# A change to a kernel

A Trainium2 kernel in Tile for eight cores. Each change is traced through the code before it is run; then its result is given, and at the end why.

## The inputs

From the reference program:

~~~python
D_MODEL = 2048
BATCH = 1
SEQ = 512
DEPTH = 1
GRID_W = 64
CTX_LEN = 256
EPS = 1e-6
NEG_INF = -1e30
CONV_CH = D_MODEL // 4
CONV_K = 31
NA_HEADS = 16
NA_HD = D_MODEL // 32
NA_DIM = NA_HEADS * NA_HD
NA_KH_MAX = 8
NA_KW = 16
NA_QB = 16
NA_KB = 32
HG_HEADS = 4
HG_DK = D_MODEL // 16
HG_DV = HG_DK
HG_DIM = HG_HEADS * HG_DK
HG_CHUNK = 64
MIX_DIM = CONV_CH + NA_DIM + HG_DIM
OFF_NA = 2 * CONV_CH
OFF_HG = OFF_NA + 3 * NA_DIM
IN_DIM = OFF_HG + 5 * HG_DIM
N_GROUPS = 4
EXP_PER_GROUP = 8
N_EXPERTS = N_GROUPS * EXP_PER_GROUP
TOP_K = 2
D_EXPERT = D_MODEL // 4
MOE_BLOCK = 128
kernel_name = "hybrid_conv_natten_hgrn2_hmoe_dit"
_drawn_inputs = setup_float32
def setup_float32(seed: int = 0) -> dict:
    key = jax.random.key(0)
    ks = jax.random.split(key, 26)
    f32 = jnp.float32
    D = D_MODEL
    inv = D ** -0.5
    def nrm(k, shape, s):
        return jax.random.normal(k, shape, f32) * s
    return {
        "x": nrm(ks[0], (BATCH, SEQ, D), 1.0),
        "c": nrm(ks[1], (BATCH, D), 1.0),
        "ctx": nrm(ks[2], (BATCH, CTX_LEN, D), 1.0),
        "c_ctx": nrm(ks[3], (D,), 1.0),
        "w_ada": nrm(ks[4], (DEPTH, D, 6 * D), 0.5 * inv),
        "b_ada": nrm(ks[5], (DEPTH, 6 * D), 0.02),
        "g_mix": 1.0 + nrm(ks[6], (DEPTH, D), 0.02),
        "g_ffn": 1.0 + nrm(ks[7], (DEPTH, D), 0.02),
        "w_in": nrm(ks[8], (DEPTH, D, IN_DIM), inv),
        "conv_w": nrm(ks[9], (DEPTH, CONV_K, CONV_CH), CONV_K ** -0.5),
        "conv_b": nrm(ks[10], (DEPTH, CONV_CH), 0.02),
        "conv_ln_g": 1.0 + nrm(ks[11], (DEPTH, CONV_CH), 0.02),
        "conv_ln_b": nrm(ks[12], (DEPTH, CONV_CH), 0.02),
        "na_rpb": nrm(ks[13], (DEPTH, NA_HEADS, 2 * NA_KH_MAX - 1, 2 * NA_KW - 1), 0.1),
        "hgrn_lb": nrm(ks[14], (DEPTH, 2, HG_DIM), 0.5),
        "hgrn_norm_g": 1.0 + nrm(ks[15], (DEPTH, HG_DIM), 0.02),
        "w_out": nrm(ks[16], (DEPTH, MIX_DIM, D), MIX_DIM ** -0.5),
        "w_router_group": nrm(ks[17], (DEPTH, D, N_GROUPS), inv),
        "b_router_group": nrm(ks[18], (DEPTH, N_GROUPS), 0.01),
        "w_router_expert": nrm(ks[19], (DEPTH, D, N_EXPERTS), inv),
        "b_router_expert": nrm(ks[20], (DEPTH, N_EXPERTS), 0.01),
        "w_exp_gate": nrm(ks[21], (DEPTH, N_EXPERTS, D, D_EXPERT), inv),
        "w_exp_up": nrm(ks[22], (DEPTH, N_EXPERTS, D, D_EXPERT), inv),
        "w_exp_down": nrm(ks[23], (DEPTH, N_EXPERTS, D_EXPERT, D), D_EXPERT ** -0.5),
        "g_final": 1.0 + nrm(ks[24], (D,), 0.02),
    }
def setup_float32(seed=0):
    import zlib
    import numpy as np
    out = dict(_drawn_inputs(seed))
    spreads = {}
    factors = {'ctx': 2.679,
     'b_ada': 2.992,
     'g_mix': 8.0,
     'g_ffn': 4.912,
     'conv_b': 33.758,
     'conv_ln_g': 24.355,
     'conv_ln_b': 23.146,
     'na_rpb': 8.0,
     'hgrn_norm_g': 8.0,
     'b_router_group': 7.736,
     'b_router_expert': 8.0,
     'g_final': 8.318}
    for name, (base, spread) in spreads.items():
        noise = np.random.default_rng([zlib.crc32(name.encode()), seed]).standard_normal(out[name].shape)
        drawn = base * np.exp(spread * noise) if base else spread * noise
        out[name] = jnp.asarray(drawn.astype(out[name].dtype))
    for name, factor in factors.items():
        out[name] = (out[name] * factor).astype(out[name].dtype)
    return out
def setup_inputs():
    return {k: jnp.asarray(v).astype(jnp.bfloat16) for k, v in setup_float32(0).items()}
~~~

## The kernel

This version passes the check below. Parts that the changes do not touch are left out, as marked.

~~~python
import numpy as np
from concourse import bass, mybir
from concourse.replica_groups import (
    PhysicalAddress,
    get_dma_mask_from_physical,
    logical_to_physical_core_id,
)
from concourse.kernels.custom_comms.mesh import (
    tile_mesh_allgather_device,
    tile_mesh_alltoall_device,
)
BF = mybir.dt.bfloat16
F16 = mybir.dt.float16
# ... lines 14 to 18 left out
AX = mybir.AxisListType
GROUPS = [list(range(8))]
EPS = 1e-6
D = 2048
T = 512
L = 256
N = T + L
# ... lines 26 to 32 left out
def _const_table():
# ... lines 34 to 45 left out
    cc = np.arange(64)[None, :]
# ... lines 47 to 78 left out
def _body(tc, ins, outs):
    nc = tc.nc
    PE, V, S, G, SP = nc.tensor, nc.vector, nc.scalar, nc.gpsimd, nc.sync
    pidv = V.partition_id()
# ... lines 83 to 86 left out
    mod2_d = nc.dram_tensor("mod2_d", [8, 8, 128], F32)
# ... lines 88 to 90 left out
    x = ins["x"][0]
    ctx = ins["ctx"][0]
    w_in = ins["w_in"][0]
    out = outs[0][0]
# ... lines 95 to 100 stand in the diff
    turn = [0]
    def psb(shape, dt=F32):
        return pp.tile(shape, dt, name="b1", tag="b1")
    def psc(shape, dt=F32):
        return pp.tile(shape, dt, name="c1", tag="c1")
    def ps1(shape, dt=F32):
        turn[0] ^= 1
        return (psb if turn[0] else psc)(shape, dt)
    def ps2(shape, dt=F32):
        return pp2.tile(shape, dt, name="b2", tag="b2")
# ... lines 111 to 117 stand in the diff
    pid = SP.partition_id()
    bat = cp.tile([1, 6, 256], BF, name="bat")
    wada = ins["w_ada"][0].rearrange("(p k) f -> p k f", k=16)
# ... lines 121 to 130 left out
    SP.dma_start(out=bat[:], in_=ins["b_ada"][0:1, :].rearrange("a (s c) -> a s c", c=D)[:, :, bass.ds(pid * 256, 256)])
    ct = cp.tile([128, 1056], F32, name="ct")
    o0 = 0
    parts = {}
    for nm, w in (("id", 128), ("el", 128), ("ec", 128), ("tri", 128), ("sum2", 128), ("win", 64), ("iota", 96), ("j64", 64), ("i64", 64), ("j128", 128)):
        parts[nm] = ct[:, o0 : o0 + w]
        o0 += w
    idf = parts["id"]
    gm16 = cp.tile([16, 128], BF, name="gm16")
    SP.dma_start(out=gm16[:], in_=ins["g_mix"][0].rearrange("(k p) -> k p", p=128))
    dirt = cp.tile([128, 2], F32, name="dirt")
    SP.dma_start(out=dirt[:], in_=dirs_d[bass.ds(pid, 1), :, :].rearrange("a p c -> (a p) c"))
# ... lines 143 to 145 left out
        SP.dma_start(out=xt[i // 2][:, i % 2, :], in_=x[i * 128 : (i + 1) * 128, :])
    SP.dma_start(out=ct[:], in_=const_d[:])
# ... lines 148 to 156 left out
    def wload(dst, off, w):
        SP.dma_start(out=dst, in_=w_in_v[:, :, bass.ds(SP.snap(off), w)])
    W["hz"], W["hq"] = Whh[:, :, 0:128], Whh[:, :, 128:256]
    W["k"], W["q"] = Wkq[:, :, 0:128], Wkq[:, :, 128:256]
    mhalf = cp.tile([128, 8], F32, name="mhalf")
# ... lines 162 to 173 stand in the diff
    thc = wk.tile([128, 2, 16], F32, name="thc")
    S.activation(thc[:], cc16[:], AF.Tanh, scale=0.5)
    V.scalar_tensor_tensor(thc[:], thc[:], 1.0, cc16[:], ALU.add, ALU.mult)
    sc = cp.tile([128, 16, 2], F16, name="sc")
    V.tensor_scalar(sc[:].rearrange("p k v -> p v k"), thc[:], 0.5, None, ALU.mult)
    pa = psc([128, 4, 2])
    for h in range(2):
        for j in range(2):
            for kt in range(16):
                mm(pa[:, h * 2 + j, :], wa0[h][:, kt, j * 128 : j * 128 + 128], sc[:, kt, :], kt == 0, False)
            mm(pa[:, h * 2 + j, :], bat[:, h, j * 128 : j * 128 + 128], onesb[0:1, 0:2], False, True)
    m1 = cp.tile([128, 8], F32, name="m1")
    V.tensor_copy(m1[:], pa[:].rearrange("p a v -> p (a v)"))
    mc = cp.tile([128, 8, 8], F32, name="mc")
    tile_mesh_allgather_device(tc, mc[:], m1[:], "R p f -> S p R f", replica_groups=GROUPS)
    fence = cp.tile([1, 64], F32, name="fence")
    SP.dma_start(out=fence[:, 0:8], in_=mc[0:1, 0, :])
    Whv = E(1, [128, 16, 256])
    W["hi"], W["v"] = Whv[:, :, 0:128], Whv[:, :, 128:256]
    Wcc = E(0, [128, 16, 256])
    Wg = wk.tile([128, 16, 64], BF, name="Wg")
# ... lines 195 to 199 left out
        SP.dma_start(out=xt[2][:, i, :], in_=ctx[i * 128 : (i + 1) * 128, :])
# ... lines 201 to 206 left out
    zr = wk.tile([1, 128], BF, name="zr")
    G.memset(zr[:], 0.0)
# ... lines 209 to 224 stand in the diff
    for o in (0, 128):
        G.tensor_copy(Wcc[:, :, o + 64 : o + 128], Wcc[:, :, o : o + 64])
# ... lines 227 to 237 left out
    def stats(a, b):
# ... lines 239 to 241 left out
        for i in range(a, b):
            dg = wk.tile([128, 128], F32, name="dg", tag="dg", bufs=2)
# ... lines 244 to 266 left out
    def prep(kt, v):
        t0, n = ((0, 4), (4, 2))[v]
        px = ppx.tile([128, n * 128], BF, name="px", tag="px")
# ... lines 270 to 274 left out
    def bcol(nm, n=1):
        pb = psc([128, 2])
        for kt in range(16):
# ... lines 278 to 283 left out
        for kt in range(16):
# ... lines 285 to 287 left out
    zs = wk.tile([128, N], F32, name="zs")
    def hz_post(pt, a, b, o, bz):
        zf = wk.tile([128, T], F32, name="zf", tag="f512", bufs=2)
        w = b - a
# ... lines 292 to 299 stand in the diff
        V.tensor_tensor(kf[:, 0:w], pt[:], rbc[:, a:b], ALU.mult)
        S.activation(kh[:, a:b], kf[:, 0:w], AF.Identity, bias=bk)
        V.scalar_tensor_tensor(kl[:, a:b], kf[:, 0:w], bk, kh[:, a:b], ALU.add, ALU.subtract)
    bz = bcol("hz", 2)
    pt, pg, pa = psb([128, T]), psb([128, T]), psc([128, T])
    for kt in range(16):
# ... lines 306 to 315 left out
    gf = wk.tile([128, T], F32, name="gf", tag="f512", bufs=2)
    V.tensor_tensor(gf[:], pg[:], rbc[:, 0:T], ALU.mult)
    sg2 = wk.tile([128, T], F32, name="sg2", tag="sg")
    S.activation(sg2[:], gf[:], AF.Tanh, scale=0.5, bias=bgh[:])
# ... lines 320 to 326 stand in the diff
    squares(4, 6)
    stats(4, 6)
    ylc = E(8, [128, 16, 256], F16)
    for kt in range(16):
        prep(kt, 1)
    ppx.release()
    pp2 = tc.alloc_tile_pool(name="ps2", bufs=2, space=bass.MemoryType.PSUM, reuse_waits="tile")
# ... lines 334 to 361 left out
    bb = wk.tile([128, N], F32, name="bb")
    V.tensor_tensor_scan(bb[:], rs1[:], lf[:], 0.0, ALU.mult, ALU.add)
    bv = bb[:].rearrange("p (c t) -> p c t", t=128)
# ... lines 365 to 377 stand in the diff
        mm(pb[:, 0:256], shs[:, kt, :], Whv[:, kt, :], kt == 0, kt == 15)
    for kt in range(16):
        mm(pb[:, 256:320], shs[:, kt, :], Wg[:, kt, :], kt == 0, kt == 15)
# ... lines 381 to 385 left out
    mm(pbl[:], parts["el"][0:2, :], br2[:], True, True)
    mm(pbc[:], parts["ec"][0:2, :], br2[:, 0:256], True, True)
# ... lines 388 to 394 stand in the diff
            for i in range(n):
                a = (t0 + i) * 128
                for kt in range(16):
# ... lines 398 to 402 left out
    UR = kp.tile([128, 2, 8, 256], F32, name="UR", tag="UR")
    U, Rv = UR[:, 0, :, :], UR[:, 1, :, :]
    G.memset(U[0:64, :, 128:256], 0.0)
    pt = psb([128, 4, 64])
    for i in range(4):
        for kt in range(16):
            for lo in range(2):
                mm(pt[:, i, :], yv(lo, kt, i * 128, i * 128 + 128), Wg[:, kt, :], kt == 0 and lo == 0, kt == 15 and lo == 1)
    for i in range(4):
        for hh in range(2):
            sl = slice(hh * 64, hh * 64 + 64)
            V.scalar_tensor_tensor(U[64:128, 2 * i + hh, 192:256], pt[sl, i, :], rst[sl, i : i + 1], bias_l[sl, 256:320], ALU.mult, ALU.add)
    drt = PE.snap(pidt % 2)
# ... lines 416 to 423 stand in the diff
        for i in range(n):
# ... lines 425 to 431 stand in the diff
    G.tensor_copy(q16[:], qs[:])
    G.tensor_copy(k16[:], ks[:, L:N])
    def level(lv):
        if lv == 0:
            XL, XR = k16, q16
        else:
# ... lines 438 to 446 left out
            X = wk.tile([128, T], F16, name="X", tag="X", bufs=2)
# ... lines 448 to 460 left out
    def w_out_load(kind, jj, slot):
        wo = ins["w_out"][0]
        t = E(slot, [128, 2, D])
        if kind in (0, 3):
            o = (0 if kind == 0 else 1536) + jj * 256
            SP.dma_start(out=t[:], in_=wo[o : o + 256, :].rearrange("(j p) f -> p j f", p=128))
        else:
            src = wo[512:1536, :].rearrange("(j r h d) f -> h r d j f", j=4, r=2, h=2, d=64)
            for r2 in range(2):
                SP.dma_start(out=t[r2 * 64 : r2 * 64 + 64, :, :], in_=src[kind - 1, r2][:, 2 * jj : 2 * jj + 2, :])
        return t
# ... lines 472 to 486 left out
    wos = {}
    wos[0, 0] = w_out_load(0, 0, 0)
    wos[0, 1] = w_out_load(0, 1, 2)
    wos[1, 0] = w_out_load(1, 0, 3)
    wos[1, 1] = w_out_load(1, 1, 4)
    wos[2, 0] = w_out_load(2, 0, 11)
    bk = bcol("k", 2)
    pt = proj_t("k", 2, 0, T)
    k_post(pt, 0, T, bk[:, 0:1])
    level(2)
# ... lines 497 to 504 stand in the diff
    pt = proj_t("q", 2, 0, T)
    qf = wk.tile([128, T], F32, name="qf", tag="f512", bufs=2)
    V.tensor_tensor(qf[:], pt[:], rbc[:, 0:T], ALU.mult)
# ... lines 508 to 510 left out
    for h in range(2):
        sl = slice(h * 64, h * 64 + 64)
        src = qf[sl, :].rearrange("p (r c) -> p r c", c=64)
# ... lines 514 to 517 left out
    nat("v", 1, va, 128)
    level(6)
    level(7)
# ... lines 521 to 530 stand in the diff
        mm(pu[:], kn[:, c, :], vl[:, c, :], False, True)
        if c == 0:
            V.tensor_copy(st[:], pu[:])
        else:
# ... lines 535 to 541 stand in the diff
    ex = {}
    def expert_tile(e, nm, hf, slot):
        src = ins[nm][0, bass.ds(SP.snap(pid * 4 + e), 1)].rearrange("a (k p) f -> p (a k) f", p=128)
        if slot not in ex:
# ... lines 546 to 549 left out
        else:
            t = ex[slot].rearrange("p (k f) -> p k f", k=8)
            SP.dma_start(out=t, in_=src[:, hf * 8 : hf * 8 + 8, :])
        return t
    def expert_load(n):
# ... lines 555 to 565 stand in the diff
        ps = ps2([128, 1024])
        win = TT[:, 7 - r : 15 - r, :].rearrange("p a b -> p (a b)")
        mm(ps[:, 0:512], jb[:], win, True, False)
        mm(ps[:, 0:512], qbh[:, r, :], kh[:, 0:512], False, False)
        mm(ps[:, 0:512], qbh[:, r, :], kl[:, 0:512], False, False)
        mm(ps[:, 0:512], qbl[:, r, :], kh[:, 0:512], False, True)
# ... lines 572 to 588 stand in the diff
            V.tensor_copy(PT[:], ptp[:])
        po = psb([128, 64])
        for i in range(6):
            for h in range(2):
                sl = slice(h * 64, h * 64 + 64)
                mm(po[sl, :], PT[:, i, sl], va[:, i, sl], i == 0, i == 5)
# ... lines 595 to 603 stand in the diff
    pt = psb([64, 8, 64])
    for s in range(8):
        mm(pt[:, s, :], onesb[0:1, 0:64], cb[:], True, False)
# ... lines 607 to 618 stand in the diff
        V.scalar_tensor_tensor(rv, tv[:, :, ::-1], w1, rv, ALU.mult, ALU.add)
        return r
    attr = unflip(att, "attr")
# ... lines 622 to 638 left out
    wo_c = [wos[0, 0], wos[0, 1]]
    wo_n = [[wos[1, 0], wos[1, 1]], [wos[2, 0], wos[2, 1]]]
# ... lines 641 to 664 stand in the diff
        return t[:, c * 512 : c * 512 + 512].rearrange("p (R d) -> p R d", R=2)
    xm = wk.tile([128, 1024], BF, name="xm")
    for dh in range(2):
        SP.dma_start(out=xm[dh * 64 : dh * 64 + 64, :], in_=x[bass.ds(pid * 64, 64), dh * 1024 : dh * 1024 + 1024])
    gff = gload(ins["g_ffn"][0], "gff")
    wr4 = wk.tile([128, 16, 4], BF, name="wr4")
    wr32 = wk.tile([128, 16, 32], BF, name="wr32")
    for t, nm in ((wr4, "w_router_group"), (wr32, "w_router_expert")):
        SP.dma_start(out=t[:].rearrange("p (q c) f -> p q (c f)", q=4), in_=ins[nm][0].rearrange("(q p c) f -> p q (c f)", q=4, c=4))
    br = wk.tile([64, 36], BF, name="br")
# ... lines 675 to 727 stand in the diff
        for j in range(4):
            PE.transpose(pm[:, j, :], Mx[:, j * 128 : (j + 1) * 128], idh[:])
        S.copy(MT[:, g3 * 4 : g3 * 4 + 4, :], pm[:])
    py = ps2([128, 1024])
    steps = []
    for j in range(4):
        steps.append((MT[:, j, 0:64], wo_n[0][j // 2][:, j % 2, :]))
        steps.append((MT[:, j, 64:128], wo_n[1][j // 2][:, j % 2, :]))
    for j in range(4):
        steps.append((MT[:, 4 + j, 0:64], wo_c[j // 2][:, j % 2, :]))
# ... lines 738 to 751 stand in the diff
            PE.transpose(ph[:, q, :], src(q), idf)
        S.copy(th[:, c * 4 : c * 4 + 4, :], ph[:])
        V.tensor_tensor(tl[:, c * 4 : c * 4 + 4, :], ph[:], th[:, c * 4 : c * 4 + 4, :], ALU.subtract)
    def logits(th, tl):
        pl = ps1([64, 36])
        i = 0
        for c in range(8):
            for hT in (th, tl):
                for dh in range(2):
# ... lines 761 to 780 stand in the diff
        V.tensor_tensor(halves(x1, c), halves(py, c), vec(0, c), ALU.mult)
        V.tensor_tensor(x1[:, cs], x1[:, cs], xm[:, cs], ALU.add)
        S.activation(hb[:, cs], x1[:, cs], AF.Square, accum_out=ss[:, c : c + 1])
        V.tensor_tensor(halves(xg, c), halves(x1, c), vec(2, c), ALU.mult)
        split_t(lambda q: xg[:, c * 512 + q : c * 512 + 512 : 4], c, hTh, hTl)
    def rms_rows(s, n, nm):
        pz = ps1([128, 1])
        for i in range(n):
            mm(pz[:], parts["sum2"], s[:, i : i + 1], i == 0, i == n - 1)
        m = wk.tile([128, 2], F32, name=nm)
        V.tensor_scalar(m[:, 0:1], pz[:], 1.0 / D, EPS, ALU.mult, ALU.add)
        G.tensor_tensor(m[:, 1:2], m[:, 0:1], mhalf[:, 0:1], ALU.pow)
        return m[:, 1:2]
    r2 = rms_rows(ss, 2, "r2m")
# ... lines 795 to 810 stand in the diff
    pen = wk.tile([64, 4], F32, name="pen")
    V.tensor_scalar(pen[:], lg[:, 0:4], gm[:], 1.0, ALU.is_equal, ALU.subtract)
# ... lines 813 to 827 left out
    V.reciprocal(wa[:], wa[:])
    Wr = wk.tile([64, 32], F32, name="Wr")
# ... lines 830 to 867 stand in the diff
    G.tensor_scalar(thr[:], parts["iota"][0:1, 0:16], float(EXT), float(CAP), ALU.mult, ALU.add)
    V.tensor_scalar(thr[:], thr[:], mx[:], None, ALU.is_lt)
# ... lines 870 to 873 left out
    def pieces(first, second):
        flat = [first, second[:, 0:2048], second[:, 2048:4096]]
        return [t.rearrange("p (s f) -> p s f", s=8) for t in flat]
# ... lines 877 to 883 stand in the diff
        G.tensor_tensor(sw[:].rearrange("p t e c -> p (t e) c"), sv, Wf.unsqueeze(2).to_broadcast([128, 16, n]), ALU.mult)
        return sel, sw
# ... lines 886 to 897 stand in the diff
                else:
                    V.tensor_copy(xT[:, kg * g + q, :, c0 : c0 + n], px[:, q, :, :])
    def scatter_weights(sw, tag):
# ... lines 901 to 954 left out
    def arm(big):
        w4 = [r + [None] * (6 - len(r)) for r in ew]
        todo = list(specs)
        def refill(slots):
            for slot in slots:
# ... lines 960 to 967 stand in the diff
            yo = wk.tile([128, D], BF, name="yo", tag="yo")
# ... lines 969 to 995 left out
    with cmp.Else():
# ... lines 997 to 1011 stand in the diff
            cc.wait_inc(cc.sems[i], 16, acquire=[fb[i]])
    for i, (c0, w) in enumerate(PIECES):
# ... lines 1014 to 1026 left out
    with tc.collective(replica_groups=GROUPS, shared_outs=[og[:]], sems=2) as cc:
        for arm in tc.SwitchCoreId([mybir.EngineType.Pool]):
# ... lines 1029 to 1032 left out
            for c in range(2):
                if rank:
                    cc.remote_dma(og[:, c, rank, :], ob[:, c * 512 : c * 512 + 512], remote_sem=cc.sems[c], pid=to.pnc, routing_id=to.rid, dma_engine_mask=masks[rank])
            if rank == 0:
                cc.wait_entry_barrier(synchronizes=[])
                for c in range(2):
                    cc.wait_inc(cc.sems[c], sum(m.bit_count() for m in masks[1:]), acquire=[og[:, c, :, :]])
    ov = out.rearrange("(r j) (d c f) -> c d j r f", r=8, d=2, c=2)
    for c in range(2):
        for dh in range(2):
            sl = slice(dh * 64, dh * 64 + 64)
            SP.dma_start(out=ov[c, dh][:, 0, :], in_=ob[sl, c * 512 : c * 512 + 512])
    for c in range(2):
# ... lines 1046 to 1050 stand in the diff
~~~

## The check

Each version is built for the chip and then run in the instruction-level simulator with its race detector on. The run must end, and the outputs must be finite and agree with the reference within bounds. A version can fail by a data race, a semaphore race, a deadlock, NaN or inf, wrong values, a read of memory that it has not written, or a refusal by the build. The simulator fills memory that was never written with NaN and refuses most reads of bytes that still belong to an earlier tile. Tile gives a tile its slot at its first write; tiles of one tag take their slots in the order in which the code first writes them, while other ready work may be reordered; a deadlock over slots is found when the kernel is built.

## Change 1, to the kernel above

~~~diff
--- before.py
+++ after.py
@@ -95,6 +95,7 @@
     cp = tc.alloc_tile_pool(name="const", bufs=1, side="left")
     ep = tc.alloc_tile_pool(name="E", bufs=1, side="left")
     kp = tc.alloc_tile_pool(name="keep", bufs=1, side="right")
+    wkn = tc.alloc_tile_pool(name="workN", bufs=1, side="right")
     wk = tc.alloc_tile_pool(name="workA", bufs=1, side="left")
     pp = tc.alloc_tile_pool(name="ps1", bufs=2, space=bass.MemoryType.PSUM)
     ppx = tc.alloc_tile_pool(name="psx", bufs=4, space=bass.MemoryType.PSUM)
@@ -111,7 +112,7 @@
     def mm(o, l, r, first, last, skip=False):
         return PE.matmul(o, l, r, start=first, stop=last, skip_group_check=skip)
     def E(slot, shape, dt=BF):
-        return ep.tile(shape, dt, name="E%d" % slot, tag="E%d" % slot)
+        return (ep if slot < 13 else ep2).tile(shape, dt, name="E%d" % slot, tag="E%d" % slot)
     cc16 = cp.tile([128, 2, 16], BF, name="cc16")
     SP.dma_start(out=cc16[:, 0, :], in_=ins["c"][0].rearrange("(p k) -> p k", k=16))
     SP.dma_start(out=cc16[:, 1, :], in_=ins["c_ctx"][:].rearrange("(p k) -> p k", k=16))
@@ -162,12 +163,16 @@
     G.memset(mhalf[:], -0.5)
     ones = cp.tile([128, 128], F32, name="ones")
     G.memset(ones[:], 1.0)
-    onesb = cp.tile([128, 64], BF, name="onesb")
+    onesb = cp.tile([128, 128], BF, name="onesb")
     G.memset(onesb[:], 1.0)
+    trib = cp.tile([128, 128], BF, name="trib")
+    iota1 = cp.tile([128, 96], F16, name="iota1")
     idb = cp.tile([128, 128], BF, name="idb")
     G.tensor_copy(idb[:], idf)
     idh = cp.tile([128, 128], F16, name="idh")
     G.tensor_copy(idh[:], idf)
+    G.tensor_copy(trib[:], parts["tri"])
+    G.tensor_scalar(iota1[:], parts["iota"], 1.0, None, ALU.add)
     rs1 = wk.tile([128, N], BF, name="rs1")
     G.memset(rs1[:], 1.0)
     G.memset(rs1[:, 0::128], 0.0)
@@ -209,16 +214,16 @@
     SP.dma_start(out=rpb_d[:, 0:RPB], in_=zr[:, 0:RPB])
     SP.dma_start(out=rpb_d[:, RPB + RPW :], in_=zr[:])
     SP.dma_start(out=rpb_d[:, RPB : RPB + RPW], in_=ins["na_rpb"][0, bass.ds(pid * 2, 2), :, :].rearrange("a b c -> (a b c)").unsqueeze(0))
-    cwn = wk.tile([16, 2, 64], BF, name="cwn")
+    cwn = wkn.tile([16, 2, 64], BF, name="cwn")
     G.memset(cwn[:], 0.0)
     cw = ins["conv_w"][0]
     SP.dma_start(out=cwn[0:15, :, :], in_=cw[0:30, bass.ds(pid * 64, 64)].rearrange("(j t) c -> j t c", t=2))
     SP.dma_start(out=cwn[15:16, 0, :], in_=cw[30:31, bass.ds(pid * 64, 64)])
-    cb = wk.tile([1, 64], BF, name="cb")
+    cb = wkn.tile([1, 64], BF, name="cb")
     SP.dma_start(out=cb[:], in_=ins["conv_b"][0:1, bass.ds(pid * 64, 64)])
     msk = wk.tile([128, 8, 128], U8, name="msk")
     SP.dma_start(out=msk[:].rearrange("p a b -> p (a b)"), in_=masks_d[:])
-    TT = wk.tile([128, 15, 64], BF, name="TT")
+    TT = wkn.tile([128, 15, 64], BF, name="TT")
     for h in range(2):
         src = bass.AP(rpb_d, RPB + h * 465 + 15 - 63, [[1, 64], [31, 15], [1, 64]])
         SP.dma_start(out=TT[h * 64 : (h + 1) * 64, :, :], in_=src)
@@ -292,8 +297,8 @@
         V.tensor_tensor(zf[:, 0:w], pt[:], rbc[:, a:b], ALU.mult)
         V.tensor_scalar(zs[:, o : o + w], zf[:, 0:w], w0, bz, ALU.mult, ALU.add)
         V.scalar_tensor_tensor(zs[:, o : o + w], zf[:, 0:w][:, ::-1], w1, zs[:, o : o + w], ALU.mult, ALU.add)
-    kh = wk.tile([128, N], F16, name="kh")
-    kl = wk.tile([128, N], F16, name="kl")
+    kh = wkn.tile([128, N], F16, name="kh")
+    kl = wkn.tile([128, N], F16, name="kl")
     def k_post(pt, a, b, bk):
         kf = wk.tile([128, T], F32, name="kf", tag="f512", bufs=2)
         w = b - a
@@ -320,7 +325,7 @@
     af = wk.tile([128, T], F32, name="af", tag="f512", bufs=2)
     V.tensor_tensor(af[:], pa[:], rbc[:, 0:T], ALU.mult)
     V.tensor_scalar(af[:], af[:], ba[:, 0:1], None, ALU.add)
-    H2 = wk.tile([128, T + 32], F16, name="H2")
+    H2 = wkn.tile([128, T + 32], F16, name="H2")
     G.memset(H2[:], 0.0)
     V.scalar_tensor_tensor(H2[0:64, 15 : 15 + T], sg2[0:64, :], 1.0, af[0:64, :], ALU.add, ALU.mult)
     V.scalar_tensor_tensor(H2[64:128, 14 : 14 + T], sg2[64:128, :], 1.0, af[64:128, :], ALU.add, ALU.mult)
@@ -365,13 +370,13 @@
     kd = wk.tile([128, N], F32, name="kd", tag="h1")
     V.tensor_tensor(kd[:].rearrange("p (c t) -> p c t", t=128), bv[:, :, 127:128].to_broadcast([128, 6, 128]), bv, ALU.subtract)
     S.activation(kd[:], kd[:], AF.Exp)
-    khat = wk.tile([128, N], F16, name="khat")
+    khat = wkn.tile([128, N], F16, name="khat")
     G.tensor_tensor(khat[:], kd[:], ks[:], ALU.mult)
-    dl = wk.tile([128, 6], F32, name="dl")
+    dl = wkn.tile([128, 6], F32, name="dl")
     S.activation(dl[:], bb[:, 127::128], AF.Exp)
     qe = wk.tile([128, T], F32, name="qe", tag="h2")
     S.activation(qe[:], bb[:, L:N], AF.Exp)
-    qx = wk.tile([128, T], F16, name="qx")
+    qx = wkn.tile([128, T], F16, name="qx")
     G.tensor_tensor(qx[:], qe[:], qs[:], ALU.mult)
     pb = psc([2, 320])
     for kt in range(16):
@@ -388,7 +393,7 @@
     S.copy(bias_l[:], pbl[:])
     S.copy(bias_c[:], pbc[:])
     inat = wk.tile([128, 6, 128], F32, name="inat")
-    va = wk.tile([128, 6, 128], F16, name="va")
+    va = wkn.tile([128, 6, 128], F16, name="va")
     def nat(nm, passes, dst, o):
         for t0, n in ((0, 4), (4, 2)):
             pt = psb([128, n, 128])
@@ -416,8 +421,8 @@
     J = wk.tile([128, 128], F32, name="J")
     G.tensor_scalar(J[:], idf, w0, None, ALU.mult)
     V.scalar_tensor_tensor(J[:], parts["j128"], w1, J[:], ALU.mult, ALU.add)
-    vh = wk.tile([128, 6, 128], F16, name="vh")
-    vl = wk.tile([128, 6, 128], F16, name="vl")
+    vh = wkn.tile([128, 6, 128], F16, name="vh")
+    vl = wkn.tile([128, 6, 128], F16, name="vl")
     inf = inat[:].rearrange("p a b -> p (a b)")
     for s0, n, t0 in ((0, 2, 4), (2, 4, 0)):
         pi = psc([128, n, 128])
@@ -425,7 +430,7 @@
             mm(pi[:, i, :], J[:], inf[:, bass.ds(PE.snap((t0 + i + drt * (n - 1 - 2 * i)) * 128), 128)], True, True)
         S.copy(vh[:, s0 : s0 + n, :], pi[:])
         V.tensor_tensor(vl[:, s0 : s0 + n, :], pi[:], vh[:, s0 : s0 + n, :], ALU.subtract)
-    att = wk.tile([128, 4, 128], F16, name="att")
+    att = wkn.tile([128, 4, 128], F16, name="att")
     G.memset(att[:], 0.0)
     q16 = wk.tile([128, T], F16, name="q16")
     k16 = wk.tile([128, T], F16, name="k16")
@@ -497,8 +502,8 @@
     pt = proj_t("k", 2, T, N)
     k_post(pt, T, N, bk[:, 1:2])
     level(3)
-    qbh = wk.tile([128, 8, 128], F16, name="qbh")
-    qbl = wk.tile([128, 8, 128], F16, name="qbl")
+    qbh = wkn.tile([128, 8, 128], F16, name="qbh")
+    qbl = wkn.tile([128, 8, 128], F16, name="qbl")
     G.memset(qbh[:], 0.0)
     G.memset(qbl[:], 0.0)
     bqn = bcol("q")
@@ -521,10 +526,10 @@
     pk = psc([128, 5, 128], F16)
     for c in range(5):
         PE.transpose(pk[:, c, :], khat[:, c * 128 : (c + 1) * 128], idh[:])
-    kn = wk.tile([128, 5, 128], F16, name="kn")
+    kn = wkn.tile([128, 5, 128], F16, name="kn")
     S.copy(kn[:], pk[:])
-    st = wk.tile([128, 128], F32, name="st")
-    sth = wk.tile([128, 4, 128], F16, name="sth")
+    st = wkn.tile([128, 128], F32, name="st")
+    sth = wkn.tile([128, 4, 128], F16, name="sth")
     for c in range(5):
         pu = psc([128, 128])
         mm(pu[:], kn[:, c, :], vh[:, c, :], True, False)
@@ -535,7 +540,10 @@
             V.scalar_tensor_tensor(st[:], st[:], dl[:, c : c + 1], pu[:], ALU.mult, ALU.add)
         if c >= 1:
             G.tensor_copy(sth[:, c - 1, :], st[:])
-    order = [10, 1, 5, 6, 7, 13, 14, 3, 4, 11, 8, 0, 2, 12, 9, 15, 16]
+    wk.release()
+    ep2 = tc.alloc_tile_pool(name="E2", bufs=1, side="left", reuse_waits="tile")
+    pre = tc.alloc_tile_pool(name="pre", bufs=1, side="left", reuse_waits="tile")
+    order = [10, 5, 6, 7, 1, 13, 14, 15, 16, 17, 18, 11, 8, 0, 2, 12, 9]
     seq = list(order)
     specs = [(e, nm, hf) for e in range(4) for nm, hf in EXPERT_TILES]
     ew = [[] for _ in range(4)]
@@ -555,11 +563,11 @@
         for _ in range(n):
             e, nm, hf = specs.pop(0)
             ew[e].append(expert_tile(e, nm, hf, seq.pop(0)))
-    jb = wk.tile([128, 128], BF, name="jb")
+    jb = wkn.tile([128, 128], BF, name="jb")
     G.memset(jb[:], 0.0)
     for h in range(2):
         G.tensor_copy(jb[h * 64 : h * 64 + 64, h * 64 : h * 64 + 64], parts["j64"][h * 64 : h * 64 + 64, :])
-    winb = wk.tile([128, 64], BF, name="winb")
+    winb = wkn.tile([128, 64], BF, name="winb")
     G.tensor_copy(winb[:], parts["win"])
     G.tensor_tensor(TT[:], TT[:], winb[:].unsqueeze(1).to_broadcast([128, 15, 64]), ALU.add)
     def na_row(r):
@@ -572,17 +580,17 @@
         mm(ps[:, 512:768], qbh[:, r, :], kh[:, 512:768], True, False)
         mm(ps[:, 512:768], qbh[:, r, :], kl[:, 512:768], False, False)
         mm(ps[:, 512:768], qbl[:, r, :], kh[:, 512:768], False, True)
-        nm = wk.tile([128, 1], F32, name="nm", tag="nm", bufs=2)
+        nm = wkn.tile([128, 1], F32, name="nm", tag="nm", bufs=2)
         V.tensor_reduce(nm[:], ps[:, 0:768], AX.X, ALU.max, negate=True)
-        P = wk.tile([128, 768], F16, name="P", tag="P", bufs=2)
-        sm = wk.tile([128, 1], F32, name="sm", tag="sm", bufs=2)
+        P = wkn.tile([128, 768], F16, name="P", tag="P", bufs=2)
+        sm = wkn.tile([128, 1], F32, name="sm", tag="sm", bufs=2)
         S.activation(P[:], ps[:, 0:768], AF.Exp, bias=nm[:], accum_out=sm[:])
-        rc = wk.tile([128, 1], F32, name="rc", tag="rc", bufs=2)
+        rc = wkn.tile([128, 1], F32, name="rc", tag="rc", bufs=2)
         V.reciprocal(rc[:], sm[:])
         ptp = psc([128, 6, 128], F16)
         for i in range(6):
             PE.transpose(ptp[:, i, :], P[:, i * 128 : (i + 1) * 128], idh[:])
-        PT = wk.tile([128, 6, 128], F16, name="PT", tag="PT", bufs=2)
+        PT = wkn.tile([128, 6, 128], F16, name="PT", tag="PT", bufs=2)
         if r % 2:
             S.copy(PT[:], ptp[:])
         else:
@@ -595,9 +603,9 @@
         V.tensor_scalar(U[:, r, 0:64], po[:], rc[:], None, ALU.mult)
     pcw = psc([128, 16], BF)
     PE.transpose(pcw[:], cwn[:].rearrange("j t c -> j (t c)"), idb[0:16, 0:16])
-    wcol = wk.tile([128, 16], F32, name="wcol")
+    wcol = wkn.tile([128, 16], F32, name="wcol")
     V.tensor_scalar(wcol[:], pcw[:], 0.5, None, ALU.mult)
-    Dg = wk.tile([128, 16, 64], BF, name="Dg")
+    Dg = wkn.tile([128, 16, 64], BF, name="Dg")
     G.tensor_tensor(Dg[:], parts["i64"].unsqueeze(1).to_broadcast([128, 16, 64]), wcol[:].unsqueeze(2).to_broadcast([128, 16, 64]), ALU.mult)
     for r in range(4):
         na_row(r)
@@ -607,12 +615,24 @@
         for j in range(16):
             mm(pt[:, s, :], H2[:, s * 64 + 2 * j : s * 64 + 2 * j + 64], Dg[:, j, :], False, j == 15)
     S.copy(U[0:64, :, 64:128], pt[:])
-    wos[2, 1] = w_out_load(2, 1, 8)
     wos[3, 0] = w_out_load(3, 0, 12)
     wos[3, 1] = w_out_load(3, 1, 9)
-    expert_load(5)
+    expert_load(1)
+    wos[2, 1] = w_out_load(2, 1, 8)
+    expert_load(6)
+    lng = pre.tile([128, 512], BF, name="lng")
+    lnb = pre.tile([64, 512], BF, name="lnb")
+    SP.dma_start(out=lng[0:64, :], in_=ins["conv_ln_g"][0].partition_broadcast(64))
+    SP.dma_start(out=lng[64:128, :], in_=ins["hgrn_norm_g"][0].partition_broadcast(64))
+    SP.dma_start(out=lnb[:], in_=ins["conv_ln_b"][0].partition_broadcast(64))
+    modv = pre.tile([128, 4, 6, 128], F32, name="modv")
+    for dh in range(2):
+        SP.dma_start(out=modv[dh * 64 : dh * 64 + 64, :, :, :].rearrange("p R q c -> p R (q c)"), in_=mod2_d[dh * 4 : dh * 4 + 4, 0:6, :].rearrange("R q c -> R (q c)").partition_broadcast(64))
+    G.tensor_scalar(lng[:], lng[:], 0.5, None, ALU.mult)
+    G.tensor_scalar(lnb[:], lnb[:], 0.5, None, ALU.mult)
+    expert_load(1)
     def unflip(t, nm):
-        r = wk.tile([128, 512], F16, name=nm)
+        r = wkn.tile([128, 512], F16, name=nm)
         G.tensor_scalar(r[:], t[:].rearrange("p a b -> p (a b)") if len(t.shape) == 3 else t[:], w0, None, ALU.mult)
         rv = r[:].rearrange("p (b t) -> p b t", t=64)
         tv = t[:].rearrange("p a (b t) -> p (a b) t", t=64) if len(t.shape) == 3 else t[:].rearrange("p (b t) -> p b t", t=64)
@@ -641,24 +661,14 @@
     wo_h = [wos[3, 0], wos[3, 1]]
     tile_mesh_alltoall_device(tc, Rv, U, replica_groups=GROUPS)
     SP.dma_start(out=fence[:, 8:16], in_=Rv[0:1, 0, 0:8])
-    wk.release()
+    wkn.release()
+    kp2 = tc.alloc_tile_pool(name="keep2", bufs=1, side="right", reuse_waits="tile")
     wk = tc.alloc_tile_pool(name="workB", bufs=1, side="left", reuse_waits="tile")
-    kp2 = tc.alloc_tile_pool(name="keep2", bufs=1, side="right", reuse_waits="tile")
-    def bload(ap, p, w, nm):
-        t = wk.tile([128, w], BF, name=nm)
-        SP.dma_start(out=t[p : p + 64, :], in_=ap.partition_broadcast(64))
-        return t
-    lng = bload(ins["conv_ln_g"][0], 0, 512, "lng")
-    lnb = bload(ins["conv_ln_b"][0], 0, 512, "lnb")
-    hng = bload(ins["hgrn_norm_g"][0], 64, 512, "hng")
     def gload(ap, nm):
         t = (kp2 if nm == "gfi" else wk).tile([128, 1024], BF, name=nm)
         for dh in range(2):
             SP.dma_start(out=t[dh * 64 : dh * 64 + 64, :], in_=ap[dh * 1024 : dh * 1024 + 1024].partition_broadcast(64))
         return t
-    modv = wk.tile([128, 4, 8, 128], F32, name="modv")
-    for dh in range(2):
-        SP.dma_start(out=modv[dh * 64 : dh * 64 + 64, :, :, :].rearrange("p R q c -> p R (q c)"), in_=mod2_d[dh * 4 : dh * 4 + 4, :, :].rearrange("R q c -> R (q c)").partition_broadcast(64))
     def vec(h, c):
         return modv[:, 2 * c : 2 * c + 2, 2 * h : 2 * h + 2, :].rearrange("p R j c -> p R (j c)")
     def halves(t, c):
@@ -675,53 +685,52 @@
     SP.dma_start(out=br[:, 0:4], in_=ins["b_router_group"][0].partition_broadcast(64))
     SP.dma_start(out=br[:, 4:36], in_=ins["b_router_expert"][0].partition_broadcast(64))
     gfi = gload(ins["g_final"][:], "gfi")
-    wr = wk.tile([128, 16, 36], BF, name="wr")
-    G.tensor_copy(wr[:, :, 0:4], wr4[:])
-    G.tensor_copy(wr[:, :, 4:36], wr32[:])
-    M1 = wk.tile([128, 512], F16, name="M1")
-    M2 = wk.tile([128, 512], F16, name="M2")
+    expert_load(1)
+    M12 = wk.tile([128, 2, 512], F16, name="M12", tag="t2k")
+    M1, M2 = M12[:, 0, :], M12[:, 1, :]
     M3 = wk.tile([128, 512], F16, name="M3")
     G.memset(M3[0:64, :], 0.0)
-    S.copy(M1[:].rearrange("p (r d) -> p r d", d=64), Rv[:, :, 0:64])
-    cv = wk.tile([64, 512], F32, name="cv", tag="t1")
-    cvv = cv[:].rearrange("p (r d) -> p r d", d=64)
+    cvsq = wk.tile([128, 2, 512], F32, name="cvsq", tag="t4k")
+    cv, sq = cvsq[0:64, 0, :], cvsq[:, 1, :]
+    cvv = cv.rearrange("p (r d) -> p r d", d=64)
+    conv_in = Rv[0:64, :, 64:128]
     mu = wk.tile([64, 1], F32, name="mu")
-    V.tensor_reduce(mu[:], Rv[0:64, :, 64:128], AX.XY, ALU.add)
-    V.tensor_scalar(mu[:], mu[:], 1.0 / 512, None, ALU.mult)
-    V.tensor_scalar(cvv, Rv[0:64, :, 64:128], mu[:], None, ALU.subtract)
-    sq = wk.tile([128, 512], F32, name="sq", tag="t2")
+    S.activation(sq[0:64, :].rearrange("p (r d) -> p r d", d=64), conv_in, AF.Copy, scale=1.0 / 512, accum_out=mu[:])
+    S.copy(M1.rearrange("p (r d) -> p r d", d=64), Rv[:, :, 0:64])
+    ho = wk.tile([128, 4, 128], F32, name="ho", tag="ho")
+    hh = ho[64:128, :, :]
+    V.tensor_tensor(hh, Rv[64:128, 0::2, 64:192], Rv[64:128, 1::2, 64:192], ALU.add)
+    V.tensor_scalar(cvv, conv_in, mu[:], None, ALU.subtract)
     vs = wk.tile([128, 4], F32, name="vs")
     G.memset(vs[0:64, :], 1.0)
-    S.activation(sq[0:64, :], cv[:], AF.Square, accum_out=vs[0:64, 0:1])
-    ho = wk.tile([128, 4, 128], F32, name="ho", tag="t4")
-    hh = ho[64:128, :, :]
-    V.tensor_tensor(hh, Rv[64:128, 0::2, 64:192], Rv[64:128, 1::2, 64:192], ALU.add)
-    sqh = sq[64:128, :].rearrange("p (a b) -> p a b", b=128)
-    G.tensor_tensor(sqh, hh, hh, ALU.mult)
-    V.tensor_reduce(vs[64:128, :], sqh, AX.X, ALU.add)
-    V.tensor_scalar(vs[0:64, :], vs[0:64, :], 1.0 / 512, EPS, ALU.mult, ALU.add)
-    V.tensor_scalar(vs[64:128, :], vs[64:128, :], 1.0 / 128, EPS, ALU.mult, ALU.add)
+    S.activation(sq[0:64, :], cv, AF.Square, scale=512.0 ** -0.5, accum_out=vs[0:64, 0:1])
+    for h in range(4):
+        V.scalar_tensor_tensor(sq[64:128, h * 128 : h * 128 + 128], hh[:, h, :], 1.0 / 128, hh[:, h, :], ALU.mult, ALU.mult, accum_out=vs[64:128, h : h + 1])
+    V.tensor_scalar(vs[:], vs[:], EPS, None, ALU.add)
     rs = wk.tile([128, 4], F32, name="rs")
     G.tensor_tensor(rs[:], vs[:], mhalf[:, 0:4], ALU.pow)
-    V.scalar_tensor_tensor(cv[:], cv[:], rs[0:64, 0:1], lng[0:64, :], ALU.mult, ALU.mult)
-    V.tensor_tensor(cv[:], cv[:], lnb[0:64, :], ALU.add)
-    sgg = wk.tile([128, 512], F32, name="sgg", tag="t5")
+    sgg = wk.tile([128, 512], F32, name="sgg", tag="sgg")
     gg = Rv[64:128, :, 192:256]
     sgv = sgg[64:128, :].rearrange("p (r d) -> p r d", d=64)
     S.activation(sgv, gg, AF.Tanh, scale=0.5)
-    S.activation(sgg[0:64, :], cv[:], AF.Tanh, scale=0.5)
-    cvh = wk.tile([64, 512], F32, name="cvh", tag="t2")
-    G.tensor_scalar(cvh[:], cv[:], 0.5, None, ALU.mult)
-    V.scalar_tensor_tensor(M2[0:64, :], sgg[0:64, :], 1.0, cvh[:], ALU.add, ALU.mult)
     V.scalar_tensor_tensor(sgv, sgv, 1.0, gg, ALU.add, ALU.mult)
-    G.tensor_tensor(sgg[64:128, :], sgg[64:128, :], hng[64:128, :], ALU.mult)
-    V.scalar_tensor_tensor(hh, hh, 0.5, rs[64:128, :].unsqueeze(2).to_broadcast([64, 4, 128]), ALU.mult, ALU.mult)
     hf = hh.rearrange("p a b -> p (a b)")
+    G.tensor_tensor(sgg[64:128, :], sgg[64:128, :], lng[64:128, :], ALU.mult)
+    V.scalar_tensor_tensor(cv, cv, rs[0:64, 0:1], lng[0:64, :], ALU.mult, ALU.mult)
+    V.tensor_tensor(cv, cv, lnb[:], ALU.add)
+    S.activation(sgg[0:64, :], cv, AF.Tanh)
     V.tensor_tensor(hf, hf, sgg[64:128, :], ALU.mult)
+    V.scalar_tensor_tensor(M2[0:64, :], sgg[0:64, :], 1.0, cv, ALU.add, ALU.mult)
+    V.tensor_tensor(hh, hh, rs[64:128, :].unsqueeze(2).to_broadcast([64, 4, 128]), ALU.mult)
     S.copy(M2[64:128, :], hf)
     V.tensor_tensor(M3[64:128, :], hf, M2[64:128, :], ALU.subtract)
     two = kp.tile([128, 2, 4096], BF, name="two", tag="UR")
-    ex[13], ex[14] = two[:, 0, :], two[:, 1, :]
+    ex[17], ex[18] = two[:, 0, :], two[:, 1, :]
+    wr = wk.tile([128, 16, 36], BF, name="wr")
+    V.tensor_copy(wr[:, :, 0:4], wr4[:])
+    V.tensor_copy(wr[:, :, 4:36], wr32[:])
+    for c in range(2):
+        V.scalar_tensor_tensor(vec(2, c), vec(2, c), 1.0, halves(gff, c), ALU.add, ALU.mult)
     MT = wk.tile([128, 12, 128], F16, name="MT")
     for g3, Mx in enumerate((M1, M2, M3)):
         pm = ps1([128, 4, 128], F16)
@@ -738,14 +747,13 @@
     for j in range(4):
         steps.append((MT[:, 4 + j, 64:128], wo_h[j // 2][:, j % 2, :]))
         steps.append((MT[:, 8 + j, 64:128], wo_h[j // 2][:, j % 2, :]))
-    for i, (l, w) in enumerate(steps):
-        for c in range(2):
-            for dh in range(2):
-                mm(py[dh * 64 : dh * 64 + 64, c * 512 : c * 512 + 512], l, w[:, dh * 1024 + c * 512 : dh * 1024 + c * 512 + 512], i == 0, i == len(steps) - 1)
-    ga2 = kp2.tile([128, 1024], F32, name="ga2")
-    for c in range(2):
-        G.tensor_scalar(vec(2, c), vec(2, c), 1.0, None, ALU.add)
-        G.tensor_tensor(vec(2, c), vec(2, c), halves(gff, c), ALU.mult)
+    def project(a, b):
+        for i in range(a, b):
+            l, w = steps[i]
+            for c in range(2):
+                for dh in range(2):
+                    mm(py[dh * 64 : dh * 64 + 64, c * 512 : c * 512 + 512], l, w[:, dh * 1024 + c * 512 : dh * 1024 + c * 512 + 512], i == 0, i == len(steps) - 1)
+    project(0, 12)
     def split_t(src, c, th, tl):
         ph = ps1([128, 4, 128])
         for q in range(4):
@@ -761,20 +769,20 @@
                     mm(pl[:], hT[:, c, dh * 64 : dh * 64 + 64], wr[:, dh * 8 + c, :], i == 0, i == 31)
                     i += 1
         return pl
-    hTh = wk.tile([128, 8, 128], F16, name="hTh", tag="hTh")
-    hTl = wk.tile([128, 8, 128], F16, name="hTl", tag="hTl")
-    sh2 = wk.tile([128, 1024], F32, name="sh2", tag="xg")
+    hTh = wk.tile([128, 8, 128], F16, name="hTh", tag="ho")
+    hTl = wk.tile([128, 8, 128], F16, name="hTl", tag="sgg")
     for c in range(2):
-        G.tensor_copy(halves(sh2, c), vec(1, c))
-        split_t(lambda q: sh2[:, c * 512 + q : c * 512 + 512 : 4], c, hTh, hTl)
+        split_t(lambda q: vec(1, c)[:, :, q::4], c, hTh, hTl)
+    project(12, 16)
     psw = logits(hTh, hTl)
     swb = wk.tile([64, 36], F32, name="swb")
     V.tensor_tensor(swb[:], psw[:], br[:], ALU.add)
+    project(16, 20)
     x1 = kp2.tile([128, 1024], F32, name="x1")
-    xg = wk.tile([128, 1024], F32, name="xg", tag="xg")
-    hb = wk.tile([128, 1024], BF, name="hb")
-    hTh = wk.tile([128, 8, 128], F16, name="hTh", tag="hTh")
-    hTl = wk.tile([128, 8, 128], F16, name="hTl", tag="hTl")
+    xg = wk.tile([128, 1024], F32, name="xg", tag="t4k")
+    hb = wk.tile([128, 1024], BF, name="hb", tag="t2k")
+    hTh = wk.tile([128, 8, 128], F16, name="hTh", tag="ho")
+    hTl = wk.tile([128, 8, 128], F16, name="hTl", tag="sgg")
     ss = wk.tile([128, 2], F32, name="ss")
     for c in range(2):
         cs = slice(c * 512, c * 512 + 512)
@@ -795,16 +803,14 @@
     for c in range(2):
         cs = slice(c * 512, c * 512 + 512)
         V.scalar_tensor_tensor(halves(hb, c), halves(xg, c), r2, vec(1, c), ALU.mult, ALU.add)
-    for c in range(2):
-        G.tensor_copy(halves(ga2, c), vec(3, c))
     plg = logits(hTh, hTl)
-    expert_load(6)
+    expert_load(5)
     lg = wk.tile([64, 36], F32, name="lg")
     V.scalar_tensor_tensor(lg[:], plg[:], r2[0:64, :], swb[:], ALU.mult, ALU.add)
     gm = wk.tile([64, 1], F32, name="gm")
     V.tensor_reduce(gm[:], lg[:, 0:4], AX.X, ALU.max)
     ngm = wk.tile([64, 1], F32, name="ngm")
-    G.tensor_scalar(ngm[:], gm[:], -1.0, None, ALU.mult)
+    V.tensor_scalar(ngm[:], gm[:], -1.0, None, ALU.mult)
     ge = wk.tile([64, 4], F32, name="ge")
     gs = wk.tile([64, 1], F32, name="gs")
     S.activation(ge[:], lg[:, 0:4], AF.Exp, bias=ngm[:], accum_out=gs[:])
@@ -830,38 +836,40 @@
     V.tensor_scalar(Wr[:], le[:], t8[:, 0:1], None, ALU.is_equal)
     V.scalar_tensor_tensor(Wr[:], eq2[:], pe2[:], Wr[:], ALU.mult, ALU.add)
     V.tensor_scalar(Wr[:], Wr[:], wa[:], None, ALU.mult)
-    Hh = kp2.tile([128, 8, 1024], BF, name="Hh", tag="Hh")
+    Hh = [E(3 + c, [128, 8, 512]) for c in range(2)]
     Wt = kp2.tile([128, 4, 32], F32, name="Wt")
-    with tc.collective(replica_groups=GROUPS, shared_outs=[Hh[:], Wt[:]], sems=2) as cc:
-        s0, s1 = cc.sems
-        cc.remote_dma_broadcast_einops(Hh[:], hb[:], remote_sem=s0, repeat="R (d t p) f -> S (R p) (d t) f", sizes=dict(d=2, t=4, p=16))
-        cc.remote_dma_broadcast_einops(Wt[:], Wr[:], remote_sem=s1, repeat="R (t p) f -> S (R p) t f", sizes=dict(t=4, p=16))
-        cc.wait_inc(s1, 16, acquire=[Wt[:]])
-        cc.wait_inc(s0, 16, acquire=[Hh[:]])
+    with tc.collective(replica_groups=GROUPS, shared_outs=[Hh[0][:], Wt[:], Hh[1][:]], sems=3) as cc:
+        sh, sw, sl = cc.sems
+        hbs = dict(d=2, t=4, p=16)
+        cc.remote_dma_broadcast_einops(Hh[0][:], hb[:, 0:512], remote_sem=sh, repeat="R (d t p) f -> S (R p) (d t) f", sizes=hbs)
+        cc.remote_dma_broadcast_einops(Wt[:], Wr[:], remote_sem=sw, repeat="R (t p) f -> S (R p) t f", sizes=dict(t=4, p=16))
+        cc.remote_dma_broadcast_einops(Hh[1][:], hb[:, 512:1024], remote_sem=sl, repeat="R (d t p) f -> S (R p) (d t) f", sizes=hbs)
+        cc.wait_inc(sw, 16, acquire=[Wt[:]])
+        cc.wait_inc(sh, 16, acquire=[Hh[0][:]])
+        cc.wait_inc(sl, 16, acquire=[Hh[1][:]])
     SP.dma_start(out=fence[:, 16:24], in_=Wt[0:1, 0, 0:8])
-    expert_load(10 - 6)
+    expert_load(3)
+    ga2 = kp2.tile([128, 1024], F32, name="ga2")
+    for dh in range(2):
+        SP.dma_start(out=ga2[dh * 64 : dh * 64 + 64, :].rearrange("p (R f) -> p R f", R=4), in_=mod2_d[dh * 4 : dh * 4 + 4, 6:8, :].rearrange("R q c -> R (q c)").partition_broadcast(64))
     wk.release()
+    pre.release()
     wk = tc.alloc_tile_pool(name="workC", bufs=1, side="left", reuse_waits="tile")
-    three = wk.tile([128, 2, 4096], BF, name="three")
-    ex[15], ex[16] = three[:, 0, :], three[:, 1, :]
-    expert_load(2)
+    Wv = Wt[:, :, bass.ds(pidv * 4, 4)]
+    mk = wk.tile([128, 16], BF, name="mk")
+    V.tensor_scalar(mk[:].rearrange("p (a b) -> p a b", b=4), Wv, 0.0, None, ALU.is_gt)
+    prk = ps1([128, 16])
+    mm(prk[:], trib[:], mk[:], True, False)
+    for t in range(1, 4):
+        mm(prk[:, t * 4 : 16], onesb[:], mk[:, 0 : 16 - t * 4], False, t == 3)
+    rk = wk.tile([128, 16], F16, name="rk")
+    V.scalar_tensor_tensor(rk[:], prk[:], 1.0, mk[:], ALU.add, ALU.mult)
     Wm = wk.tile([128, 4, 4], F32, name="Wm")
-    V.tensor_copy(Wm[:], Wt[:, :, bass.ds(pidv * 4, 4)])
-    mk = wk.tile([128, 4, 4], F32, name="mk")
-    V.tensor_scalar(mk[:], Wm[:], 0.0, None, ALU.is_gt)
-    pre = wk.tile([128, 5, 4], F32, name="pre")
-    G.memset(pre[:, 0, :], 0.0)
-    for t in range(4):
-        V.tensor_tensor(pre[:, t + 1, :], pre[:, t, :], mk[:, t, :], ALU.add)
-    prk = ps1([128, 16])
-    mm(prk[:], parts["tri"], mk[:].rearrange("p a b -> p (a b)"), True, False)
-    mm(prk[:], ones[:], pre[:, 0:4, :].rearrange("p a b -> p (a b)"), False, True)
-    rk = wk.tile([128, 16], F32, name="rk")
-    V.scalar_tensor_tensor(rk[:], prk[:], 1.0, mk[:].rearrange("p a b -> p (a b)"), ALU.add, ALU.mult)
-    V.tensor_scalar(rk[:], rk[:], -1.0, None, ALU.add)
+    V.tensor_copy(Wm[:], Wv)
     Wf = Wm[:].rearrange("p a b -> p (a b)")
     pct = ps1([1, 4])
-    mm(pct[:], ones[:, 0:1], pre[:, 4, :], True, True)
+    for t in range(4):
+        mm(pct[:], onesb[:, 0:1], mk[:, t * 4 : t * 4 + 4], t == 0, t == 3)
     mx = wk.tile([1, 1], F32, name="mx")
     V.tensor_reduce(mx[:], pct[:], AX.X, ALU.max)
     thr = wk.tile([1, 16], F32, name="thr")
@@ -877,7 +885,7 @@
     fa = pieces(ex[order[12]], ex[order[13]])
     def select(ranks, n, tag):
         sel = wk.tile([128, 4, 4, n], F16, name="Sel" + tag, tag="Sel")
-        io = parts["iota"][:, 0:n].unsqueeze(1).to_broadcast([128, 16, n])
+        io = iota1[:, 0:n].unsqueeze(1).to_broadcast([128, 16, n])
         sv = sel[:].rearrange("p t e c -> p (t e) c")
         V.tensor_tensor(sv, io, ranks.unsqueeze(2).to_broadcast([128, 16, n]), ALU.is_equal)
         sw = wk.tile([128, 4, 4, n], F16, name="SelW" + tag, tag="SelW")
@@ -886,12 +894,12 @@
     xT = wk.tile([128, 16, 4, CAP + EXT], BF, name="xT")
     def gather(sel, n, c0):
         g = 128 // n
-        for kg in range(16 // g):
+        for kg in (kg for c in range(2) for d in range(2) for kg in range((d * 8 + c * 4) // g, (d * 8 + c * 4 + 4) // g)):
             px = ps1([128, g, 4, n])
             for q in range(g):
                 kt = kg * g + q
                 for t in range(4):
-                    mm(px[:, q, :, :].rearrange("p a b -> p (a b)"), Hh[:, (kt // 8) * 4 + t, (kt % 8) * 128 : (kt % 8) * 128 + 128], sel[:, t, :, :].rearrange("p a b -> p (a b)"), t == 0, t == 3)
+                    mm(px[:, q, :, :].rearrange("p a b -> p (a b)"), Hh[kt % 8 // 4][:, (kt // 8) * 4 + t, (kt % 4) * 128 : (kt % 4) * 128 + 128], sel[:, t, :, :].rearrange("p a b -> p (a b)"), t == 0, t == 3)
             for q in range(g):
                 if q % 2:
                     S.copy(xT[:, kg * g + q, :, c0 : c0 + n], px[:, q, :, :])
@@ -960,8 +968,12 @@
                 if todo:
                     e, nm, hf = todo.pop(0)
                     w4[e][EXPERT_TILES.index((nm, hf))] = expert_tile(e, nm, hf, slot)
+        if not big:
+            for c in range(2):
+                ex[3 + c] = Hh[c][:].rearrange("p a b -> p (a b)")
+            refill((3, 4))
         if big:
-            r2k = wk.tile([128, 16], F32, name="r2k")
+            r2k = wk.tile([128, 16], F16, name="r2k")
             V.tensor_scalar(r2k[:], rk[:], -float(CAP), None, ALU.add)
             sel, sw = select(r2k[:], EXT, "x")
             gather(sel, EXT, CAP)
@@ -997,15 +1009,15 @@
         arm(True)
     wk.release()
     wk = tc.alloc_tile_pool(name="workD", bufs=1, side="left", reuse_waits="tile")
-    fbt = kp2.tile([128, 8192], BF, name="fb", tag="Hh")
-    fb = pieces(fbt[:, 0:4096], fbt[:, 4096:8192])
+    fbt = [ex[order[14 + c]] for c in range(2)]
+    fb = pieces(fbt[0], fbt[1])
     x2 = wk.tile([128, 1024], F32, name="x2")
     jk2 = wk.tile([128, 1024], BF, name="jk2")
     s3 = wk.tile([128, 3], F32, name="s3")
     ob = wk.tile([128, 1024], BF, name="ob")
     og = wk.tile([128, 2, 8, 512], BF, name="og")
     V.memset(og[:], 0.0)
-    with tc.collective(replica_groups=GROUPS, shared_outs=[fbt[:]], sems=3) as cc:
+    with tc.collective(replica_groups=GROUPS, shared_outs=fbt, sems=3) as cc:
         for i in range(3):
             cc.remote_dma_broadcast_einops(fb[i], fa[i], remote_sem=cc.sems[i], rearrange="R p S f -> S p R f")
         for i in range(3):
@@ -1046,5 +1058,5 @@
         for dh in range(2):
             sl = slice(dh * 64, dh * 64 + 64)
             SP.dma_start(out=ov[c, dh][:, 1:8, :], in_=og[sl, c, 1:8, :])
-    for p in (kp2, kp, wk, ep, cp, pp2, pp):
+    for p in (kp2, kp, wk, ep2, ep, cp, pp2, pp):
         p.release()
~~~

### Trace

1. The hunks in diff order.
   - Pool `workN` on the right; `E` sends slots 13 and up to `ep2`.
   - `onesb` widens to 128; `trib` (BF) and `iota1` (F16) are new.
   - cwn, cb, TT, kh, kl, H2, khat, dl, qx, va, vh, vl, att, qbh, qbl, kn, st, sth, jb, winb, the `na_row` tiles, wcol, Dg and the unflip tiles move to `wkn`.
   - `wk.release()` moves up; `ep2` and `pre` open; `order` and the `expert_load` counts change; lng, lnb and a six-row modv load early.
   - `wkn.release()`; the norm block is rewritten with tags t2k, t4k, ho and sgg.
   - `py` is issued in three parts; `split_t` reads modv directly; `sh2` goes.
   - `Hh` becomes two tiles in E3 and E4, with three semaphores; ga2 comes by DMA.
   - Ranks are rebuilt; the gather order changes; a `refill((3, 4))` appears; `fbt` moves to expert slots.

2. Is anything of workA touched after its early release? Later printed lines read kh, kl, TT, qbh, qbl, va, cwn, H2, cb, att and w0/w1. All but w0/w1 moved to `wkn`; w0/w1 feed kernel-wide scalars whose definition is left out. J, inat and q16 are last read above. Lines 622 to 638 are left out. The stacks unwind in order: left cp, ep, ep2, pre, workB; right kp, wkn, then kp2.

3. Does it fit? While `wkn` lives: ep 13*8192 = 106496, ep2 32768, UR 16384, pre 1024+1024+12288 = 14336. The `wkn` sizes, with small tiles padded, add to about 32480, counting two unflip results. The printed cp tiles add to about 10016. The sum is 212480 of about 212,800 bytes (about 208 KiB). That is tight. The printed lines show no overrun.

4. Do the expert loads count out? The calls are 1+6+1+1+5+3 = 17, and `order` has 17 entries. The first takes slot 10, the next six 5,6,7,1,13,14, then 15, then 16, then 17,18,11,8,0, then 2,12,9. Slots 17 and 18 enter `ex` at `ex[17], ex[18] = two[...]`, before the call of five. Slots 11,8,0,2,12,9 hold w_out tiles until the `py` matmuls, which are all written before that call. Slots 3 and 4 left the list and serve `Hh`. Closed.

5. Could a shared tag lock up? t2k: M12, then hb; M12 is last read by the transposes into MT. t4k: cvsq, then xg, after M2 and M3 are built. ho and sgg: ho/sgg, then the first hTh/hTl, then the second pair. The first pair's readers are `logits` for psw, written before the second `split_t`. Each reader precedes the next first write in program order, so there is no cycle.

6. Is modv written before use? `mod2_d` has its writer among omitted lines, so its position against the earlier load cannot be checked. Columns 0:6 serve vec(0), vec(1) and vec(2); vec(3) is no longer called. ga2 takes columns 6:8 into R=4 blocks of 256, the same layout as the old halves. modv lives in `pre`, released after hb is made.

7. Is the norm algebra kept? conv: mu is the accumulated sum of x/512. The variance uses Square with scale 512^-0.5, so the sum is already divided by 512. lng and lnb are halved, so cv = z/2 and (tanh(z/2)+1)*z/2 is SiLU(z), as before. hgrn: each head accumulates hh*hh/128; the former 0.5 on hh now sits in lng[64:128]. `hh` starts at partition 64, as do Rv, sgg and lng there, so quadrants agree. vs columns 1 to 3 of the upper half-tile hold 1.0 from the memset.

8. Does `vec(1, c)[:, :, q::4]` give the old columns? It is [128, 2, 64], element m being R = m//64, d = 4*(m%64)+q. The old slice c*512+q+4m names the same positions through `halves`. It is a two-step free pattern of 128 float32 elements, dim 0 stepping partitions. The Trainium skill states an operand is one start address with step/count pairs, so the form is expressible. Its acceptance by the builder remains a small risk.

9. Do the parts of `py` interfere? The group keeps start on step 0 and stop on step 19; other groups run between in `ps1` tiles. The Trainium skill puts the clear of a first matmul at bank by quadrant, and two live PSUM tiles never share a bank, so partial sums survive.

10. Ranks by hand. trib covers all 16 columns with start. t=1 adds blocks 0-2 into 1-3, t=2 blocks 0-1 into 2-3, t=3 block 0 into 3; block 3 receives all earlier blocks. The start matmul set every column's bit, so each narrower one adds. rk is rank+1, or 0 when not routed; iota1 starts at 1, so zero matches nothing. In the overflow arm rk-CAP is at least 1 only for ranks from CAP. Integers to 512 are exact in F16. pct sums four one-column matmuls.

11. Hh indices: kt=0 reads tile 0 column 0; kt=5 tile 1 column 128; kt=15 tile 1, block 4+t, column 384. Those equal the old (kt%8)*128. Gather with n=64, g=2 visits kg 0,1,4,5,2,3,6,7; with n=32, g=4 it visits 0,2,1,3. Every chunk appears once.

12. Remote writes: three broadcasts use three separate semaphores, each waited at 16 with its own tile acquired. E3 and E4 are shared outs whose previous w_out readers come earlier. Only the small arm refills (3, 4), while the overflow arm still gathers from Hh. fbt is slots 2 and 12; fa is 8 and 0, so sender and receiver bytes are disjoint. Both slot tiles are complete [128, 4096] views, split by `pieces` as before.

13. Weighed: no printed line gives a certain fault. The riskiest new access is the remote write of Hh into E3/E4, closed by the last wo_n reads in `project(16, 20)` and `project(0, 12)` before the collective that names them in `shared_outs`. The space margin, the three-dimensional transpose operand and the hidden `mod2_d` writer leave some doubt. The forecast is a pass.

Verdict before the run: it passes the check (chance of passing: 73 in 100).

### Result

The version was refused by the build.

~~~text
AssertionError: matmul: the stationary operand (lhsT) lowers to [[3072, 128], [768, 2], [4, 64]], which must be a [K, M] pattern with exactly one free dimension (got 3 dims including the partition dim); slice or rearrange lhsT so its free dims merge (the compiler back end: "RHS AP can only have one free dimension")
~~~

## Why change 1 failed

Another version passed the same check. Against the failing version (the hunks that bear on the fault; 2 others are left out):

~~~diff
--- before.py
+++ after.py
@@ -757,7 +757,10 @@
     def split_t(src, c, th, tl):
         ph = ps1([128, 4, 128])
         for q in range(4):
-            PE.transpose(ph[:, q, :], src(q), idf)
+            aps = src(q)
+            w = 128 // len(aps)
+            for i, ap in enumerate(aps):
+                PE.transpose(ph[i * w : i * w + w, q, :], ap, idf)
         S.copy(th[:, c * 4 : c * 4 + 4, :], ph[:])
         V.tensor_tensor(tl[:, c * 4 : c * 4 + 4, :], ph[:], th[:, c * 4 : c * 4 + 4, :], ALU.subtract)
     def logits(th, tl):
@@ -772,7 +775,7 @@
     hTh = wk.tile([128, 8, 128], F16, name="hTh", tag="ho")
     hTl = wk.tile([128, 8, 128], F16, name="hTl", tag="sgg")
     for c in range(2):
-        split_t(lambda q: vec(1, c)[:, :, q::4], c, hTh, hTl)
+        split_t(lambda q: [vec(1, c)[:, R, q::4] for R in range(2)], c, hTh, hTl)
     project(12, 16)
     psw = logits(hTh, hTl)
     swb = wk.tile([64, 36], F32, name="swb")
@@ -790,7 +793,7 @@
         V.tensor_tensor(x1[:, cs], x1[:, cs], xm[:, cs], ALU.add)
         S.activation(hb[:, cs], x1[:, cs], AF.Square, accum_out=ss[:, c : c + 1])
         V.tensor_tensor(halves(xg, c), halves(x1, c), vec(2, c), ALU.mult)
-        split_t(lambda q: xg[:, c * 512 + q : c * 512 + 512 : 4], c, hTh, hTl)
+        split_t(lambda q: [xg[:, c * 512 + q : c * 512 + 512 : 4]], c, hTh, hTl)
     def rms_rows(s, n, nm):
         pz = ps1([128, 1])
         for i in range(n):
~~~

The fault lies in `split_t(lambda q: vec(1, c)[:, :, q::4], c, hTh, hTl)`. `split_t` passes that pattern to `PE.transpose(ph[:, q, :], src(q), idf)`, and the builder lowers a transpose's data to the stationary operand, lhsT.

`modv` is now `[128, 4, 6, 128]`, so a partition row holds 4*6*128 = 3072 elements and R steps 6*128 = 768. `vec(1, c)` takes two of the R blocks and two of the six rows of each, so j and c merge into 256 contiguous elements, of which `q::4` keeps 64 at step 4. That is the message's `[[3072, 128], [768, 2], [4, 64]]`. Since 64*4 = 256 is not 768, the two free dims cannot merge.

The deciding rule comes from the message: lhsT must have exactly one free dimension.

In the kernel before the change, `G.tensor_copy(halves(sh2, c), vec(1, c))` first packed the blocks into `sh2`, and the slice with step 4 had one free dim.

The repair cures this. The second printed hunk gives one slice per R, the first transposes each 64-column slice into `ph[i * w : i * w + w, q, :]`, and the third wraps the other caller's slice in a list. Element 64*R + k still lands on partition 64*R + k.

On a chip. The build refuses this version, so no program exists and nothing reaches a chip.

The trace in hindsight. Step 8 found the operand and its layout correctly, then went wrong: "so the form is expressible". The skill's limit of step/count pairs is a general encoding limit; it was taken as leave for lhsT, and the remaining question was called "a small risk". Step 13 repeated that doubt but named the remote write of `Hh` as the riskiest access; its "no printed line gives a certain fault" and its forecast of a pass were wrong. Step 13 also misplaced the last `wo_n` reads: `steps` holds `wo_n` at 0 to 7, `wo_c` at 8 to 11 and `wo_h` at 12 to 19, so every `wo_n` read is in `project(0, 12)` and none in `project(16, 20)`. Its conclusion that those reads come before the collective still holds.

The printed code pointed to the answer. The change deletes the `sh2` copy, whose output, sliced at step 4, was a single strided run. Elsewhere `PE.transpose(pcw[:], cwn[:].rearrange("j t c -> j (t c)"), ...)` flattens its data first, and the printed stationary operands, such as `qbh[:, r, :]` and `xg[:, c * 512 + q : c * 512 + 512 : 4]`, have one free dim. Multiplying out 768 against 256 shows that the new one cannot merge.

Step 3's additions are right, but cover only the time from workA's release to `workN`'s; workA beside `workN` was not summed.

To carry over. When a change removes a staging copy and hands a multi-block view straight to `PE.transpose` or as lhsT of a matmul, work out the steps and counts of the view and check that its free dims merge into one.
